# A change to a kernel

A Trainium2 kernel in Tile for eight cores. Each change is traced through the code before it is run; then its result is given, and at the end why.

## The inputs

From the reference program:

~~~python
D_MODEL = 1024
BATCH = 1
SEQ = 256
DEPTH = 2
DEC_BATCH = 1
DEC_SEQ = 512
PAST_LEN = 128
GRID_W = 64
HEAD_DIM = 64
AXIAL_DIM = HEAD_DIM // 2
GQA_HEADS = 8
GQA_KV_HEADS = 2
GQA_GROUP = GQA_HEADS // GQA_KV_HEADS
DIFF_HEADS = 4
DIFF_V_DIM = 2 * HEAD_DIM
GQA_Q = GQA_HEADS * HEAD_DIM
GQA_KV = GQA_KV_HEADS * HEAD_DIM
DIFF_QK = DIFF_HEADS * 2 * HEAD_DIM
DIFF_V = DIFF_HEADS * DIFF_V_DIM
MIX_WIDTH = GQA_Q + DIFF_V
IN_WIDTH = GQA_Q + 2 * GQA_KV + 2 * DIFF_QK + DIFF_V
SPLITS = (GQA_Q, GQA_Q + GQA_KV, GQA_Q + 2 * GQA_KV, GQA_Q + 2 * GQA_KV + DIFF_QK, GQA_Q + 2 * GQA_KV + 2 * DIFF_QK)
D_FF = ((8 * D_MODEL + 3 * 256 - 1) // (3 * 256)) * 256
ROPE_THETA = 10000.0
Q_BLOCK = 128
NORM_EPS = 1e-6
DIFF_NORM_EPS = 1e-5
kernel_name = "hybrid_gqa_axial_diffattn_encoder"
_drawn_inputs = setup_float32
def setup_float32(seed: int = 0) -> dict:
    key = jax.random.key(0)
    ks = jax.random.split(key, 18)
    f32 = jnp.float32
    def gain(k, shape):
        return 1.0 + 0.02 * jax.random.normal(k, shape, f32)
    return {
        "x_prompt": jax.random.normal(ks[0], (BATCH, SEQ, D_MODEL), f32),
        "x_sample": jax.random.normal(ks[1], (DEC_BATCH, DEC_SEQ, D_MODEL), f32),
        "w_in": jax.random.normal(ks[2], (DEPTH, D_MODEL, IN_WIDTH), f32) * D_MODEL ** -0.5,
        "w_out": jax.random.normal(ks[3], (DEPTH, MIX_WIDTH, D_MODEL), f32) * MIX_WIDTH ** -0.5,
        "attn_norm": gain(ks[4], (DEPTH, D_MODEL)),
        "gqa_q_norm": gain(ks[5], (DEPTH, HEAD_DIM)),
        "gqa_k_norm": gain(ks[6], (DEPTH, HEAD_DIM)),
        "diff_lambda_q1": 0.1 * jax.random.normal(ks[7], (DEPTH, HEAD_DIM), f32),
        "diff_lambda_k1": 0.1 * jax.random.normal(ks[8], (DEPTH, HEAD_DIM), f32),
        "diff_lambda_q2": 0.1 * jax.random.normal(ks[9], (DEPTH, HEAD_DIM), f32),
        "diff_lambda_k2": 0.1 * jax.random.normal(ks[10], (DEPTH, HEAD_DIM), f32),
        "diff_sub_norm": gain(ks[11], (DEPTH, DIFF_V_DIM)),
        "ffn_norm": gain(ks[12], (DEPTH, D_MODEL)),
        "w_gate_up": jax.random.normal(ks[13], (DEPTH, D_MODEL, 2 * D_FF), f32) * D_MODEL ** -0.5,
        "w_down": jax.random.normal(ks[14], (DEPTH, D_FF, D_MODEL), f32) * D_FF ** -0.5,
        "final_norm": gain(ks[15], (D_MODEL,)),
    }
def setup_float32(seed=0):
    import zlib
    import numpy as np
    out = dict(_drawn_inputs(seed))
    spreads = {}
    factors = {'gqa_q_norm': 8.0,
     'gqa_k_norm': 8.0,
     'diff_lambda_q2': 4.136,
     'diff_sub_norm': 3.656,
     'ffn_norm': 3.2,
     'final_norm': 2.842}
    for name, (base, spread) in spreads.items():
        noise = np.random.default_rng([zlib.crc32(name.encode()), seed]).standard_normal(out[name].shape)
        drawn = base * np.exp(spread * noise) if base else spread * noise
        out[name] = __import__('jax').numpy.asarray(drawn.astype(out[name].dtype))
    for name, factor in factors.items():
        out[name] = (out[name] * factor).astype(out[name].dtype)
    return out
def setup_inputs():
    return {k: jnp.asarray(v).astype(jnp.bfloat16) for k, v in setup_float32(0).items()}
~~~

## The kernel

This version passes the check below.

~~~python
import math
import numpy as np
from concourse import mybir
import concourse.bass as bass
from concourse.replica_groups import get_cc_xor_peer_info
BF = mybir.dt.bfloat16
FH = mybir.dt.float16
F32 = mybir.dt.float32
AF = mybir.ActivationFunctionType
OP = mybir.AluOpType
AX = mybir.AxisListType
ET = mybir.EngineType
G8 = [list(range(8))]
D = 1024
FF = 352
KS = (128, 128, 96)
NT = (32, 64)
EXPSET = "natural_log_exp_and_others"
def input_shard_spec():
    c = ("core_a", "core_b", "hbm")
    return {
        "x_prompt": (None, c, None),
        "x_sample": (None, c, None),
        "w_down": (None, c, None),
    }
def _angles(pos, dim):
    inv = 10000.0 ** (-np.arange(0, dim, 2, dtype=np.float64) / dim)
    a = pos.astype(np.float64)[:, None] * inv[None, :]
    return np.cos(a), np.sin(a)
def _tables():
    out = np.zeros((128, 2, 768), np.float32)
    for o, n in ((0, 512), (512, 256)):
        t = np.arange(n)
        rc, rs = _angles(t // 64, 32)
        cc, cs = _angles(t % 64, 32)
        tc, ts = _angles(t, 64)
        out[0:64, 0, o:o + n] = np.concatenate([rc, rc, cc, cc], 1).T
        out[0:64, 1, o:o + n] = np.concatenate([-rs, rs, -cs, cs], 1).T
        out[64:128, 0, o:o + n] = np.concatenate([tc, tc], 1).T
        out[64:128, 1, o:o + n] = np.concatenate([-ts, ts], 1).T
    return out.astype(np.float16)
def _mats():
    m = np.zeros((128, 3, 128), np.float16)
    m[:, 0] = np.eye(128)
    for d in range(64):
        m[d, 1, d ^ 16] = 1
        m[64 + d, 1, 64 + (d ^ 32)] = 1
    m[0:64, 2, 0:64] = 1
    return m
def kernel(tc, ins, outs):
    nc = tc.nc
    tab_d = nc.inline_tensor(_tables(), name="rope_tab")
    mat_d = nc.inline_tensor(_mats(), name="mat_tab")
    V, S, P, T = nc.vector, nc.scalar, nc.gpsimd, nc.tensor
    with tc.sbuf_pool(name="cst", bufs=1) as cst, tc.sbuf_pool(name="rcv", bufs=1) as rcv, \
            tc.sbuf_pool(name="act", bufs=1) as act, tc.psum_pool(name="ps", bufs=1) as pp:
        B = [pp.tile([128, 512], F32, name=f"B{i}") for i in range(8)]
        RX = {}
        for s in range(2):
            n = NT[s]
            RX["h", s] = rcv.tile([128, 8, 8, n], FH, name=f"rx_h{s}")
            RX["od", s] = rcv.tile([128, 8, n], FH, name=f"rx_od{s}")
            RX["og", s] = rcv.tile([128, 4, n], FH, name=f"rx_og{s}")
            for hf in range(2):
                RX["y", s, hf] = rcv.tile([128, 8, 4, n], BF, name=f"rx_y{s}{hf}")
        for s in range(2):
            RX["out", s] = rcv.tile([NT[s], 8, D], BF, name=f"rx_out{s}")
        with tc.collective(replica_groups=G8, shared_outs=[t[:] for t in RX.values()], sems=42) as cc, \
                tc.manual_schedule(engines={ET.PE, ET.Activation, ET.DVE, ET.Pool, ET.SP}):
            sem_at = [0]
            def send(dst, src, pattern, kind="rearrange", local=None, **kw):
                sem = cc.sems[sem_at[0]]
                sem_at[0] += 1
                inc = cc.remote_dma_broadcast_einops(dst, src, remote_sem=sem, local_sem=local, sizes=kw or None, **{kind: pattern})
                done.append(cc.wait_inc(sem, inc, acquire=[dst]))
            done = []
            open_ = [None]
            def gate(inst, on):
                tc.add_manual_dep(inst.ins, on.ins.name, mybir.DependencyInfo(mybir.DependencyClass.Sync, mybir.DependencyReason.DATA), reason="pace")
            x_tok = cst.tile([96, D], BF, name="x_tok")
            rows = (slice(64, 96), slice(0, 64))
            nc.sync.dma_start(out=x_tok[rows[1], :], in_=ins["x_sample"][0])
            nc.sync.dma_start(out=x_tok[rows[0], :], in_=ins["x_prompt"][0])
            mats = cst.tile([128, 3, 128], FH, name="mats")
            nc.scalar.dma_start(out=mats[:], in_=mat_d[:, :, :])
            gv2 = cst.tile([4, 128], BF, name="gv2")
            V.memset(gv2[:], 1.0)
            nc.scalar.dma_start(out=gv2[0:2, 0:64], in_=ins["gqa_q_norm"][:, :])
            nc.scalar.dma_start(out=gv2[2:4, 0:64], in_=ins["gqa_k_norm"][:, :])
            S.preload_act_table_set(EXPSET)
            pid = nc.sync.partition_id()
            ones = cst.tile([128, 128], BF, name="ones")
            V.memset(ones[:], 1.0)
            hot = cst.tile([128, 512], BF, name="hot")
            V.memset(hot[:], 0.0)
            def warm(n, bank):
                for _ in range(n):
                    T.matmul(bank[:], ones[:], hot[:], start=True, stop=True)
            gva = cst.tile([16, 128], BF, name="gva")
            nc.gpsimd.dma_start(out=gva[:], in_=ins["attn_norm"][:, :].rearrange("l (k p) -> (l k) p", p=128))
            gv = cst.tile([26, 128], BF, name="gv")
            nc.gpsimd.dma_start(out=gv[0:16, :], in_=ins["ffn_norm"][:, :].rearrange("l (k p) -> (l k) p", p=128))
            nc.gpsimd.dma_start(out=gv[16:24, :], in_=ins["final_norm"][:].rearrange("(k p) -> k p", p=128))
            nc.gpsimd.dma_start(out=gv[24:26, :], in_=ins["diff_sub_norm"][:, :])
            w_qk = [cst.tile([128, 8, 256], BF, name=f"w_qk{l}") for l in range(2)]
            w_v = [cst.tile([128, 8, 192], BF, name=f"w_v{l}") for l in range(2)]
            w_out = [cst.tile([128, 4, D], BF, name=f"w_out{i}") for i in range(2)]
            w_g = [cst.tile([128, 8, FF], BF, name=f"w_g{l}") for l in range(2)]
            w_u = [cst.tile([128, 8, FF], BF, name=f"w_u{l}") for l in range(2)]
            w_d = [cst.tile([128, 3, D], BF, name=f"w_d{l}") for l in range(2)]
            kv = (pid & 4) * 16
            dv_ = (pid & 6) * 64
            def ld_win(l, on=None, part=(0, 6)):
                r = ins["w_in"][l].rearrange("(k p) f -> p k f", p=128)
                for i, (dst, off, w) in enumerate((
                        (w_qk[l][:, :, 0:64], pid * 64, 64), (w_qk[l][:, :, 64:128], pid * 64 + 768, 64),
                        (w_qk[l][:, :, 128:192], kv + 512, 64), (w_qk[l][:, :, 192:256], pid * 64 + 1280, 64),
                        (w_v[l][:, :, 0:64], kv + 640, 64), (w_v[l][:, :, 64:192], dv_ + 1792, 128))):
                    if not part[0] <= i < part[1]:
                        continue
                    i_ = nc.sync.dma_start(out=dst, in_=r[:, :, bass.ds(off, w)])
                    if i == part[0] and on is not None:
                        gate(i_, on)
            def ld_gu(l, on=None):
                for o, w in ((0, w_g), (2816, w_u)):
                    i = nc.sync.dma_start(out=w[l][:], in_=ins["w_gate_up"][l, :, bass.ds(pid * FF + o, FF)].rearrange("(k p) f -> p k f", p=128))
                    if o == 0 and on is not None:
                        gate(i, on)
            def ld_wout(l, on):
                i = nc.sync.dma_start(out=w_out[1][:], in_=ins["w_out"][l, 512:1024, :].rearrange("(k p) f -> p k f", p=128))
                gate(i, on)
                for r in range(8):
                    nc.sync.dma_start(out=w_out[0][r * 16:(r + 1) * 16, :, :],
                                      in_=ins["w_out"][l, r * 64:r * 64 + 64, :].rearrange("(a b) f -> b a f", b=16))
            def ld_wd(l, on=None):
                i = nc.sync.dma_start(out=w_d[l][:, 0:2, :], in_=ins["w_down"][l, 0:256, :].rearrange("(k p) f -> p k f", p=128))
                if on is not None:
                    gate(i, on)
                nc.sync.dma_start(out=w_d[l][0:96, 2, :], in_=ins["w_down"][l, 256:352, :])
            base = cst.tile([128, 2, 768], FH, name="base")
            nc.sync.dma_start(out=base[:], in_=tab_d[:, :, :])
            ld_win(0, part=(0, 4))
            idf, perm = mats[:, 0, :], mats[:, 1, :]
            idb = cst.tile([128, 128], BF, name="idb")
            V.tensor_copy(idb[:], idf)
            blk = cst.tile([128, 128], BF, name="blk")
            V.tensor_copy(blk[:], mats[:, 2, :])
            eps6 = cst.tile([128, 1], F32, name="eps6")
            V.memset(eps6[:], 1e-6)
            eps5 = cst.tile([128, 1], F32, name="eps5")
            V.memset(eps5[:], 1e-5)
            epsr = cst.tile([128, 1], F32, name="epsr")
            V.memset(epsr[:], 1.0)
            V.memset(epsr[0:64, :], 1e-6)
            one1 = cst.tile([128, 1], F32, name="one1")
            V.memset(one1[:], 1.0)
            Vs = cst.tile([128, 6, 194], FH, name="Vs")
            V.memset(Vs[:, :, 0:1], 1.0)
            V.memset(Vs[:, :, 193:194], 1.0)
            Qt = {s: cst.tile([128, 8 * NT[s]], FH, name=f"Qt{s}") for s in range(2)}
            Kt = {}
            for s in range(2):
                for kind in range(2):
                    Kt[s, kind] = cst.tile([128, 8 * NT[s]], FH, name=f"Kt{s}{kind}")
                    z = slice(0, 64) if kind else slice(64, 128)
                    V.memset(Kt[s, kind][z, :], 0.0)
            for i in range(3):
                V.memset(act.tile([128, 128], FH, name=f"ot{i}")[:], 0.0)
            xT = [cst.tile([128, 8, n], F32, name=f"xT{n}") for n in NT]
            scr = [act.tile([128, 512], F32, name=f"scr{i}") for i in range(6)]
            mark = {}
            for s in range(2):
                P.memset(RX["out", s][:, 1:8, :], 0.0)
            def to_rank0():
                arrive = [cc.sems[sem_at[0] + i] for i in range(2)]
                left = [cc.sems[sem_at[0] + 2 + i] for i in range(2)]
                sem_at[0] += 4
                total = sum(bin(get_cc_xor_peer_info(r, r).peer_dma_mask).count("1") for r in range(1, 8))
                for arm in tc.SwitchCoreId([ET.Pool], n=128):
                    r = arm.logical % 8
                    to = get_cc_xor_peer_info(arm.logical, r)
                    for s in (1, 0):
                        Y = RX["out", s]
                        if r:
                            cc.remote_dma(Y[:, r, :], Y[:, 0, :], remote_sem=arrive[s], local_sem=left[s], pid=to.peer_pid,
                                          routing_id=to.peer_routing_id, dma_engine_mask=to.peer_dma_mask)
                        else:
                            cc.wait_inc(arrive[s], total, acquire=[Y[:, 1:8, :]])
                    for s in (1, 0):
                        if r:
                            cc.wait_inc(left[s], bin(to.peer_dma_mask).count("1"), acquire_for_writing=[RX["out", s][:, 0, :]],
                                        block_collective=True)
            def store(s, on=None):
                with tc.If(pid == 0):
                    i = nc.sync.dma_start(out=outs[s][0].rearrange("(r p) f -> p r f", p=NT[s]), in_=RX["out", s][:])
                    if on is not None:
                        gate(i, on)
            def norm(s, g0, bank, src=None):
                n = NT[s]
                x = xT[s]
                sq = act.tile([128, 8, n], BF, name=f"nsq{s}")
                for hf in range(1 + s):
                    ks = slice(4 * hf, 4 * hf + 4) if s else slice(0, 8)
                    S.activation(sq[:, ks], x[:, ks] if src is None else src[:, ks], AF.Square)
                xg = scr[4 + s][:, 0:8 * n].rearrange("p (k l) -> p k l", k=8)
                V.tensor_tensor(xg, x[:] if src is None else src, gT[:, g0:g0 + 8].unsqueeze(2).to_broadcast([128, 8, n]), OP.mult)
                yield
                for k in range(8):
                    T.matmul(bank[:, 0:n], ones[:], sq[:, k, :], start=(k == 0), stop=(k == 7))
                rr = act.tile([128, n], F32, name=f"nr{s}")
                S.activation(rr[:], bank[:, 0:n], AF.Ln, bias=eps6[:], scale=1.0 / D)
                S.activation(rr[:], rr[:], AF.Exp, scale=-0.5)
                h = act.tile([128, 8, n], FH, name=f"nh{s}")
                rb = rr[:].unsqueeze(1).to_broadcast([128, 8, n])
                w = 2 if s else 8
                for q in range(0, 8, w):
                    ks = slice(q, q + w)
                    mark[s] = V.tensor_tensor(h[:, ks], xg[:, ks], rr[:].unsqueeze(1).to_broadcast([128, w, n]), OP.mult)
                    send(RX["h", s][:, ks], h[:, ks], "R p k l -> S p k R l", kind="repeat")
                yield
            def finish(s, bank, tps):
                n = NT[s]
                x = xT[s]
                sq = act.tile([128, 8, n], BF, name=f"nsq{s}")
                xg = act.tile([128, 8, n], FH, name=f"nh{s}")[:].bitcast(BF)
                for hf in range(2):
                    ks = slice(4 * hf, 4 * hf + 4)
                    S.activation(sq[:, ks], x[:, ks], AF.Square)
                    V.tensor_tensor(xg[:, ks], x[:, ks], gT[:, 32 + 4 * hf:36 + 4 * hf].unsqueeze(2).to_broadcast([128, 4, n]), OP.mult)
                    yield
                for k in range(8):
                    T.matmul(bank[0:n, 0:1], sq[:, k, :], ones[:, 0:1], start=(k == 0), stop=(k == 7))
                rr = act.tile([128, n], F32, name=f"nr{s}")[0:n, 0:1]
                S.activation(rr, bank[0:n, 0:1], AF.Ln, bias=eps6[0:n, :], scale=1.0 / D)
                S.activation(rr, rr, AF.Exp, scale=-0.5)
                for i in range(2):
                    tp = tps[i][:].bitcast(BF)[0:n, 0:512]
                    for k in range(4):
                        T.transpose(tp[:, k * 128:k * 128 + 128], xg[:, 4 * i + k, :], idb[:])
                    d = RX["out", s][:, 0, i * 512:(i + 1) * 512]
                    if i:
                        V.tensor_scalar(d, tp, rr, None, OP.mult)
                    else:
                        S.activation(d, tp, AF.Copy, scale=rr)
                yield
            def drain(g):
                for _ in g:
                    pass
            warm(8, B[7])
            xps = {}
            n1 = {}
            gT = cst.tile([128, 42], F32, name="gT")
            gps = B[0][:].bitcast(BF)
            for s in (1, 0):
                n = NT[s]
                xps[s] = B[5 if s else 6][:].bitcast(BF)[:, 0:8 * n].rearrange("p (k l) -> p k l", k=8)
                for k in range(8):
                    T.transpose(xps[s][:, k, :], x_tok[rows[s], k * 128:(k + 1) * 128], idb[rows[s], rows[s]])
                if s:
                    T.transpose(gps[:, 0:16], gva[:], idb[0:16, 0:16])
                    V.tensor_copy(gT[:, 0:16], gps[:, 0:16])
                n1[s] = norm(s, 0, B[2 - s], src=xps[s])
                next(n1[s])
                if s:
                    next(n1[s])
            next(n1[0])
            g4p = B[0][:].bitcast(BF)[:, 64:68]
            T.transpose(g4p, gv2[:], idb[0:4, 0:4])
            g4 = cst.tile([128, 4], FH, name="g4")
            V.tensor_copy(g4[:], g4p)
            T.matmul(B[4][:, 0:4], perm, g4[:], start=True, stop=True)
            gc = cst.tile([128, 2, 4], F32, name="gc")
            V.tensor_copy(gc[:, 0], g4[:])
            V.tensor_copy(gc[:, 1], B[4][:, 0:4])
            V.tensor_scalar(gc[:, :, 0:2], gc[:, :, 0:2], 0.125, None, OP.mult)
            warm(3, B[7])
            for s in (1, 0):
                V.tensor_copy(xT[s][:], xps[s])
            ld_win(0, mark[1], part=(4, 6))
            lamv = cst.tile([128, 4, 2, 64], BF, name="lamv")
            for i, nm in enumerate(("diff_lambda_q1", "diff_lambda_k1", "diff_lambda_q2", "diff_lambda_k2")):
                nc.sync.dma_start(out=lamv[:, i], in_=ins[nm][:, :].unsqueeze(0).to_broadcast([128, 2, 64]))
            TB = [cst.tile([128, 2, 3, 512], FH, name=f"TB{l}") for l in range(2)]
            def rope_tab(l):
                for p in range(2):
                    for qk in range(2):
                        for i in range(2):
                            g = gc[:, i, 2 * qk + l:2 * qk + l + 1]
                            if p:
                                V.tensor_scalar(TB[l][:, i, 2, qk * 256:qk * 256 + 256], base[:, i, 512:768], g, None, OP.mult)
                            else:
                                V.tensor_scalar(TB[l][:, i, qk, :], base[:, i, 0:512], g, None, OP.mult)
            rope_tab(0)
            nlam = cst.tile([128, 2], F32, name="nlam")
            gsub = cst.tile([128, 2], F32, name="gsub")
            def late_consts():
                gl = B[R[3]][:].bitcast(BF)[:, 0:26]
                T.transpose(gl, gv[:], idb[0:26, 0:26])
                V.tensor_copy(gT[:, 16:42], gl)
                lp = cst.tile([128, 2, 2, 64], F32, name="lp")
                V.tensor_tensor(lp[:, 0], lamv[:, 0], lamv[:, 1], OP.mult)
                V.tensor_tensor(lp[:, 1], lamv[:, 2], lamv[:, 3], OP.mult)
                ls = cst.tile([128, 2, 2], F32, name="ls")
                V.tensor_reduce(ls[:], lp[:], AX.X, OP.add)
                le = cst.tile([128, 2, 2], F32, name="le")
                S.activation(le[:], ls[:], AF.Exp)
                for l in range(2):
                    li = 0.8 - 0.6 * math.exp(-0.3 * l)
                    V.tensor_tensor(nlam[:, l:l + 1], le[:, 1, l:l + 1], le[:, 0, l:l + 1], OP.subtract)
                    V.tensor_scalar(nlam[:, l:l + 1], nlam[:, l:l + 1], -li, None, OP.add)
                    V.tensor_scalar(gsub[:, l:l + 1], gT[:, 40 + l:41 + l], 1.0 - li, None, OP.mult)
            def rope(l, ci, ps, rotb, ssb, outs_, b, raw_on_act):
                raw = act.tile([128, 512], FH, name=f"raw{b}")
                sq = act.tile([128, 512], BF, name=f"rsq{b}")
                if raw_on_act:
                    S.activation(raw[:], ps[:], AF.Copy)
                else:
                    V.tensor_copy(raw[:], ps[:])
                S.activation(sq[:], ps[:], AF.Square)
                yield
                T.matmul(rotb[:], perm, raw[:], start=True, stop=True)
                T.matmul(ssb[:], blk[:], sq[:], start=True, stop=True)
                yield
                t1 = act.tile([128, 512], FH, name=f"t1{b}")
                t2 = act.tile([128, 512], FH, name=f"t2{b}")
                rs = act.tile([128, 512], FH, name=f"rs{b}")
                ln = scr[b]
                P.tensor_tensor(t1[:], raw[:], TB[l][:, 0, ci, :], OP.mult)
                S.activation(ln[:], ssb[:], AF.Ln, bias=epsr[:], scale=1.0 / 64)
                V.tensor_tensor(t2[:], rotb[:], TB[l][:, 1, ci, :], OP.mult)
                yield
                S.activation(rs[:], ln[:], AF.Exp, scale=-0.5)
                V.tensor_tensor(t1[:], t1[:], t2[:], OP.add)
                for o, r, cs in outs_:
                    V.tensor_tensor(o, t1[r, cs], rs[r, cs], OP.mult)
                yield
            def qk_proj(l, s, which, bank):
                n8 = 8 * NT[s]
                for k in range(8):
                    i = T.matmul(bank, w_qk[l][:, k, which * 128:which * 128 + 128],
                                 RX["h", s][:, k].rearrange("p r l -> p (r l)"), start=(k == 0), stop=(k == 7))
                return i
            def v_proj(l, s, j, bank, jjs=(0, 1)):
                for jj in jjs:
                    for k in range(8):
                        T.matmul(bank[:, jj * 192:jj * 192 + 192],
                                 RX["h", s][:, k].rearrange("p r l -> p (r l)")[:, (j + jj) * 128:(j + jj) * 128 + 128],
                                 w_v[l][:, k, :], start=(k == 0), stop=(k == 7))
            def v_evac(s, j, bank, on_act):
                j0 = j + (0 if s else 4)
                src = bank[:, 0:384].rearrange("p (j f) -> p j f", j=2)
                if on_act:
                    S.activation(Vs[:, j0:j0 + 2, 1:193], src, AF.Copy)
                else:
                    V.tensor_copy(Vs[:, j0:j0 + 2, 1:193], src)
            def attention(l, R, tiles):
                st = {}
                n = len(tiles)
                for t in range(n + 3):
                    if t < n:
                        s, kind, i = tiles[t]
                        nk = 8 * NT[s]
                        sb = B[R[2 + t % 2]]
                        T.matmul(sb[:, 0:nk], Qt[s][:, i * 128:i * 128 + 128], Kt[s, kind][:], start=True, stop=True)
                        nm = act.tile([128, 1], FH, name=f"nm{t % 3}")
                        V.tensor_reduce(nm[:], sb[:, 0:nk], AX.X, OP.max, negate=True)
                        st[t] = nm
                    u = t - 1
                    if 0 <= u < n:
                        s, kind, i = tiles[u]
                        nk = 8 * NT[s]
                        tb = B[R[6 + u % 2]]
                        for j in range(nk // 128):
                            T.matmul(tb[:, j * 128:j * 128 + 128], Kt[s, kind][:, j * 128:j * 128 + 128],
                                     Qt[s][:, i * 128:i * 128 + 128], start=(j == 0), stop=False)
                        T.matmul(tb[:, 0:nk], st[u][:].to_broadcast([128, 128]),
                                 idf.unsqueeze(1).to_broadcast([128, nk // 128, 128]), start=False, stop=True)
                        pT = act.tile([128, 512], FH, name=f"pT{u % 3}")
                        S.activation(pT[:, 0:nk], tb[:, 0:nk], AF.Exp)
                        st[u] = pT
                    u = t - 2
                    if 0 <= u < n:
                        s, kind, i = tiles[u]
                        nj = NT[s] // 16
                        M = 128 if kind else 64
                        pv = B[R[u % 2]][:, 0:M + 1]
                        j0 = 0 if s else 4
                        vc = slice(65, 194) if kind else slice(0, 65)
                        for j in range(nj):
                            T.matmul(pv, st[u][:, j * 128:j * 128 + 128], Vs[:, j0 + j, vc], start=(j == 0), stop=(j == nj - 1))
                        sc, oc = (128, 0) if kind else (0, 1)
                        ri = act.tile([128, 1], F32, name=f"ri{u % 3}")
                        V.reciprocal(ri[:], pv[:, sc:sc + 1])
                        ot = act.tile([128, 128], FH, name=f"ot{u % 3}")
                        if s:
                            S.activation(ot[:, 0:M], pv[:, oc:oc + M], AF.Copy, scale=ri[:])
                        else:
                            V.tensor_scalar(ot[:, 0:M], pv[:, oc:oc + M], ri[:], None, OP.mult)
                        st[u] = ot
                    u = t - 3
                    if 0 <= u < n:
                        s, kind, i = tiles[u]
                        M = 128 if kind else 64
                        nj = NT[s] // 16
                        w = 8 * NT[s]
                        ob = B[R[5]][:].bitcast(FH)[:, 0 if kind else 512:][:, 0:w]
                        T.transpose(ob[:, i * 128:i * 128 + 128], st[u][:], idf)
                        if i == nj - 1:
                            o = act.tile([M, 8, NT[s]], FH, name=f"o{kind}{s}")
                            V.tensor_copy(o[:].rearrange("p r l -> p (r l)"), ob[0:M])
                            if kind:
                                send(RX["od", s][:], o[:], "R p S l -> S p R l")
                            else:
                                send(RX["og", s][:], o[:], "R (a b) S l -> S (R b) a l", a=4, b=16)
                    yield
            on = {}
            def combine(l, s, bank):
                n = NT[s]
                dv = RX["od", s][:].rearrange("p (h s) l -> p h s l", s=2)
                oc = act.tile([128, 4, n], FH, name=f"oc{s}")
                V.scalar_tensor_tensor(oc[:], dv[:, :, 1, :], nlam[:, l:l + 1], dv[:, :, 0, :], OP.mult, OP.add)
                osq = act.tile([128, 4, n], BF, name=f"osq{s}")
                S.activation(osq[:], oc[:], AF.Square)
                yield
                T.matmul(bank[:, 0:4 * n], ones[:], osq[:], start=True, stop=True)
                yield
                rd = act.tile([128, 4, n], F32, name=f"rd{s}")
                S.activation(rd[:], bank[:, 0:4 * n], AF.Ln, bias=eps5[:], scale=1.0 / 128)
                S.activation(rd[:], rd[:], AF.Exp, scale=-0.5)
                o_ = act.tile([128, 4, n], FH, name=f"on{s}")
                V.scalar_tensor_tensor(o_[:], oc[:], gsub[:, l:l + 1], rd[:], OP.mult, OP.mult)
                on[s] = o_
                yield
            def wout(l, s, bank):
                n = NT[s]
                wb = bank[:, 0:8 * n].rearrange("p (c l) -> p c l", c=8)
                for i in range(2):
                    if i:
                        yield
                    rows = on[s] if i else RX["og", s]
                    for c in range(8):
                        for k in range(4):
                            mark["wo"] = T.matmul(wb[:, c, :], w_out[i][:, k, c * 128:(c + 1) * 128], rows[:, k, :],
                                                  start=(i == 0 and c == 0 and k == 0), stop=(i == 1 and c == 7 and k == 3))
                for hf in range(1 + s):
                    ks = slice(4 * hf, 4 * hf + 4) if s else slice(0, 8)
                    V.tensor_tensor(xT[s][:, ks], xT[s][:, ks], wb[:, ks], OP.add)
                yield
            aT = act.tile([128, 3, 768], BF, name="aT")
            def swiglu(s, m, gp, up):
                n, N = KS[m], 8 * NT[s]
                e, p = scr[m % 2 if s else 2 + m % 2], scr[2 + m % 2 if s else m % 2]
                e, p = e[0:n, 0:N], p[0:n, 0:N]
                S.activation(e, gp, AF.Exp, scale=-1.0)
                S.activation(e, e, AF.Ln, bias=one1[0:n, :])
                S.activation(e, e, AF.Exp, scale=-1.0)
                c0 = 256 if s else 0
                V.tensor_tensor(p, e, gp, OP.mult)
                V.tensor_tensor(aT[0:n, m, c0:c0 + N], p, up, OP.mult)
            def gu_s(l, m, gb, ub):
                H = RX["h", 1]
                n = KS[m]
                kk = ((0, 2), (2, 4), (4, 6), (6, 8)) if m == 0 else ((0, 8),)
                for a, z in kk:
                    for w, b in ((w_g[l], gb), (w_u[l], ub)):
                        for k in range(a, z):
                            mark["gu"] = T.matmul(b[0:n, :], w[:, k, m * 128:m * 128 + n], H[:, k].rearrange("p r l -> p (r l)"),
                                                  start=(k == 0), stop=(k == 7))
                        yield
                swiglu(1, m, gb[0:n, :], ub[0:n, :])
            def gu_p(l, m, bank):
                n = KS[m]
                H = RX["h", 0]
                for i, w in enumerate((w_g[l], w_u[l])):
                    for k in range(8):
                        T.matmul(bank[0:n, i * 256:i * 256 + 256], w[:, k, m * 128:m * 128 + n],
                                 H[:, k].rearrange("p r l -> p (r l)"), start=(k == 0), stop=(k == 7))
                yield
                swiglu(0, m, bank[0:n, 0:256], bank[0:n, 256:512])
                yield
            def down(l, s, banks):
                N = 8 * NT[s]
                c0 = 256 if s else 0
                per = 1 if s else 2
                def mm(o, m):
                    q = (o % per) * 256
                    T.matmul(banks[o // per][:, q:q + N], w_d[l][0:KS[m], m, o * 128:o * 128 + 128], aT[0:KS[m], m, c0:c0 + N],
                             start=(m == 0), stop=(m == 2))
                first = range(0, 4 * per, per)
                for o in first:
                    for m in range(2):
                        mm(o, m)
                for hf in range(2):
                    ys = act.tile([128, 8, 4, NT[s]], BF, name=f"ys{s}{hf}")
                    for o in range(hf * 4, hf * 4 + 4):
                        for m in range(2 if o in first else 0, 3):
                            mm(o, m)
                        if o % per == per - 1:
                            c = o % 4 - per + 1
                            dst = ys[:, :, c:c + per, :]
                            src = banks[o // per][:].rearrange("p (c r l) -> p r c l", c=per, r=8)
                            if (o // per) % 2:
                                S.activation(dst, src, AF.Copy)
                            else:
                                V.tensor_copy(dst, src)
                    last = l == 1 and s == 0 and hf == 1
                    send(RX["y", s, hf][:], ys[:], "R p S c l -> S p R c l", local=cc.sems[41] if last else None)
                    if last:
                        open_[0] = ys
                    yield
            def rs_sum(s, banks):
                n = NT[s]
                for hf in range(2):
                    sv = banks[hf][:, 0:4 * n]
                    for r in range(8):
                        T.matmul(sv, idb[:], RX["y", s, hf][:, r].rearrange("p c l -> p (c l)"), start=(r == 0), stop=(r == 7))
                    xs = xT[s][:, hf * 4:hf * 4 + 4, :]
                    mark["rs"] = V.tensor_tensor(xs, xs, sv.rearrange("p (c l) -> p c l", c=4), OP.add)
                    yield
            R = [3, 0, 7, 4, 1, 2, 5, 6]
            tiles = [[(s, kind, i) for kind in (1, 0) for i in range(4 if s else 2)] for s in range(2)]
            ALL, TOP, BOT = slice(0, 128), slice(0, 64), slice(64, 128)
            rp = None
            for l in range(2):
                bk = lambda i: B[R[i]]
                w5, w2 = slice(0, 512), slice(256, 512)
                g = qk_proj(l, 1, 0, bk(0)[:])
                if l == 0:
                    ld_wout(0, g)
                    ld_gu(0)
                    ld_wd(0)
                    ld_win(1)
                rA = rope(l, 0, bk(0), bk(4), bk(5), [(Qt[1][:], ALL, w5)], 0, True)
                next(rA)
                if rp is not None:
                    next(rp)
                qk_proj(l, 1, 1, bk(1)[:])
                rB = rope(l, 1, bk(1), bk(6), bk(7), [(Kt[1, 1][BOT], BOT, w5), (Kt[1, 0][TOP], TOP, w5)], 1, False)
                next(rB)
                if rp is not None:
                    drain(rp)
                    np_ = norm(0, 8, bk(7))
                    next(np_)
                next(rA)
                v_proj(l, 1, 0, bk(2))
                if rp is not None:
                    drain(np_)
                next(rA)
                next(rB)
                next(rA)
                next(rB)
                next(rB)
                v_evac(1, 0, bk(2), True)
                v_proj(l, 1, 2, bk(3))
                v_evac(1, 2, bk(3), True)
                if l == 0:
                    late_consts()
                qk_proj(l, 0, 0, bk(0)[:, 0:256])
                qk_proj(l, 0, 1, bk(0)[:, 256:512])
                rP = rope(l, 2, bk(0), bk(4), bk(0), [(Qt[0][:], ALL, slice(0, 256)), (Kt[0, 1][BOT], BOT, w2),
                                                      (Kt[0, 0][TOP], TOP, w2)], 0, True)
                next(rP)
                as_ = attention(l, R, tiles[1])
                cs = combine(l, 1, bk(4))
                for t in range(11):
                    next(as_)
                    if t in (0, 1, 4):
                        next(rP)
                    if t == 8:
                        v_proj(l, 0, 0, bk(3), (0,))
                    if t == 9:
                        next(cs)
                        v_proj(l, 0, 0, bk(3), (1,))
                next(cs)
                ap = attention(l, R, tiles[0])
                next(ap)
                next(cs)
                ws = wout(l, 1, bk(4))
                next(ws)
                v_evac(0, 0, bk(3), False)
                next(ws)
                if l == 0:
                    ld_wd(1, mark["wo"])
                n2 = norm(1, 16 + 8 * l, bk(4))
                next(n2)
                next(ap)
                next(n2)
                for _ in range(2):
                    next(ap)
                    warm(2, bk(2))
                g0 = gu_s(l, 0, bk(6), bk(7))
                cp = combine(l, 0, bk(0))
                for t in range(3):
                    next(ap)
                    next(g0)
                    if l == 0 and t == 0:
                        ld_gu(1, mark["gu"])
                    next(g0)
                next(cp)
                drain(g0)
                g1 = gu_s(l, 1, bk(2), bk(3))
                next(g1)
                next(cp)
                next(cp)
                drain(g1)
                drain(wout(l, 0, bk(0)))
                if l == 0:
                    ld_wout(1, mark["gu"])
                n2p = norm(0, 16 + 8 * l, bk(0))
                next(n2p)
                g2 = gu_s(l, 2, bk(1), bk(4))
                next(g2)
                drain(n2p)
                drain(g2)
                if l == 0:
                    rope_tab(1)
                    drain(down(l, 1, [bk(6), bk(7), bk(2), bk(3), bk(1), bk(4), bk(6), bk(7)]))
                    drain(gu_p(l, 0, bk(2)))
                    drain(rs_sum(1, [bk(0), bk(5)]))
                    nn = norm(1, 8, bk(0))
                    next(nn)
                    g1 = gu_p(l, 1, bk(3))
                    next(g1)
                    next(nn)
                    drain(g1)
                    drain(gu_p(l, 2, bk(1)))
                    drain(nn)
                    drain(down(l, 0, [bk(4), bk(6), bk(7), bk(5)]))
                    R = [R[i] for i in (2, 3, 1, 4, 6, 7, 5, 0)]
                    rp = rs_sum(0, [bk(7), bk(6)])
                else:
                    ds = down(l, 1, [bk(6), bk(7), bk(2), bk(3), bk(1), bk(4), bk(7), bk(2)])
                    next(ds)
                    drain(gu_p(l, 0, bk(5)))
                    drain(ds)
                    drain(gu_p(l, 1, bk(0)))
                    drain(gu_p(l, 2, bk(6)))
                    drain(rs_sum(1, [bk(3), bk(5)]))
                    fs = finish(1, bk(3), (bk(5), bk(6)))
                    next(fs)
                    next(fs)
                    drain(down(l, 0, [bk(1), bk(4), bk(7), bk(2)]))
                    drain(fs)
                    warm(2, bk(3))
                    rp = rs_sum(0, [bk(0), bk(1)])
                    fp = finish(0, bk(4), (bk(7), bk(2)))
                    for _ in range(2):
                        next(rp)
                        next(fp)
                    warm(1, bk(3))
                    drain(fp)
                    to_rank0()
                    cc.wait_inc(cc.sems[41], P.remote_dma_broadcast_local_sem_inc, acquire_for_writing=[open_[0][:]],
                                block_collective=True)
                    settle = nc.sync.nop()
                    for i in done:
                        gate(settle, i)
                    store(1)
                    store(0)
~~~

## The check

Each version is built for the chip and then run in the instruction-level simulator with its race detector on. The run must end, and the outputs must be finite and agree with the reference within bounds. A version can fail by a data race, a semaphore race, a deadlock, NaN or inf, wrong values, a read of memory that it has not written, or a refusal by the build. The simulator fills memory that was never written with NaN and refuses most reads of bytes that still belong to an earlier tile. Tile gives a tile its slot at its first write; tiles of one tag take their slots in the order in which the code first writes them, while other ready work may be reordered; a deadlock over slots is found when the kernel is built.

## Change 1, to the kernel above

~~~diff
--- before.py
+++ after.py
@@ -293,8 +293,8 @@
             rope_tab(0)
             nlam = cst.tile([128, 2], F32, name="nlam")
             gsub = cst.tile([128, 2], F32, name="gsub")
-            def late_consts():
-                gl = B[R[3]][:].bitcast(BF)[:, 0:26]
+            def late_consts(bank):
+                gl = bank[:].bitcast(BF)[:, 0:26]
                 T.transpose(gl, gv[:], idb[0:26, 0:26])
                 V.tensor_copy(gT[:, 16:42], gl)
                 lp = cst.tile([128, 2, 2, 64], F32, name="lp")
@@ -317,15 +317,15 @@
                 else:
                     V.tensor_copy(raw[:], ps[:])
                 S.activation(sq[:], ps[:], AF.Square)
+                t1 = act.tile([128, 512], FH, name=f"t1{b}")
+                P.tensor_tensor(t1[:], raw[:], TB[l][:, 0, ci, :], OP.mult)
                 yield
                 T.matmul(rotb[:], perm, raw[:], start=True, stop=True)
                 T.matmul(ssb[:], blk[:], sq[:], start=True, stop=True)
                 yield
-                t1 = act.tile([128, 512], FH, name=f"t1{b}")
                 t2 = act.tile([128, 512], FH, name=f"t2{b}")
                 rs = act.tile([128, 512], FH, name=f"rs{b}")
                 ln = scr[b]
-                P.tensor_tensor(t1[:], raw[:], TB[l][:, 0, ci, :], OP.mult)
                 S.activation(ln[:], ssb[:], AF.Ln, bias=epsr[:], scale=1.0 / 64)
                 V.tensor_tensor(t2[:], rotb[:], TB[l][:, 1, ci, :], OP.mult)
                 yield
@@ -334,9 +334,8 @@
                 for o, r, cs in outs_:
                     V.tensor_tensor(o, t1[r, cs], rs[r, cs], OP.mult)
                 yield
-            def qk_proj(l, s, which, bank):
-                n8 = 8 * NT[s]
-                for k in range(8):
+            def qk_proj(l, s, which, bank, ks=range(8)):
+                for k in ks:
                     i = T.matmul(bank, w_qk[l][:, k, which * 128:which * 128 + 128],
                                  RX["h", s][:, k].rearrange("p r l -> p (r l)"), start=(k == 0), stop=(k == 7))
                 return i
@@ -518,7 +517,7 @@
                     mark["rs"] = V.tensor_tensor(xs, xs, sv.rearrange("p (c l) -> p c l", c=4), OP.add)
                     yield
             R = [3, 0, 7, 4, 1, 2, 5, 6]
-            tiles = [[(s, kind, i) for kind in (1, 0) for i in range(4 if s else 2)] for s in range(2)]
+            tiles = [(s, kind, i) for s in (1, 0) for kind in (1, 0) for i in range(4 if s else 2)]
             ALL, TOP, BOT = slice(0, 128), slice(0, 64), slice(64, 128)
             rp = None
             for l in range(2):
@@ -534,84 +533,80 @@
                 next(rA)
                 if rp is not None:
                     next(rp)
-                qk_proj(l, 1, 1, bk(1)[:])
-                rB = rope(l, 1, bk(1), bk(6), bk(7), [(Kt[1, 1][BOT], BOT, w5), (Kt[1, 0][TOP], TOP, w5)], 1, False)
-                next(rB)
+                qk_proj(l, 1, 1, bk(1)[:], range(4))
                 if rp is not None:
                     drain(rp)
                     np_ = norm(0, 8, bk(7))
                     next(np_)
+                qk_proj(l, 1, 1, bk(1)[:], range(4, 8))
+                rB = rope(l, 1, bk(1), bk(6), bk(7), [(Kt[1, 1][BOT], BOT, w5), (Kt[1, 0][TOP], TOP, w5)], 1, False)
+                next(rB)
                 next(rA)
-                v_proj(l, 1, 0, bk(2))
                 if rp is not None:
                     drain(np_)
                 next(rA)
+                v_proj(l, 1, 0, bk(2), (0,))
                 next(rB)
                 next(rA)
+                v_proj(l, 1, 0, bk(2), (1,))
                 next(rB)
                 next(rB)
                 v_evac(1, 0, bk(2), True)
                 v_proj(l, 1, 2, bk(3))
                 v_evac(1, 2, bk(3), True)
-                if l == 0:
-                    late_consts()
+                as_ = attention(l, R, tiles)
                 qk_proj(l, 0, 0, bk(0)[:, 0:256])
+                next(as_)
                 qk_proj(l, 0, 1, bk(0)[:, 256:512])
                 rP = rope(l, 2, bk(0), bk(4), bk(0), [(Qt[0][:], ALL, slice(0, 256)), (Kt[0, 1][BOT], BOT, w2),
                                                       (Kt[0, 0][TOP], TOP, w2)], 0, True)
                 next(rP)
-                as_ = attention(l, R, tiles[1])
                 cs = combine(l, 1, bk(4))
-                for t in range(11):
+                for t in range(1, 11):
                     next(as_)
-                    if t in (0, 1, 4):
+                    if t in (1, 2, 4):
                         next(rP)
+                    if t == 5 and l == 0:
+                        late_consts(bk(4))
+                    if t in (7, 8):
+                        v_proj(l, 0, 0, bk(4), (t - 7,))
                     if t == 8:
-                        v_proj(l, 0, 0, bk(3), (0,))
+                        v_evac(0, 0, bk(4), False)
                     if t == 9:
                         next(cs)
-                        v_proj(l, 0, 0, bk(3), (1,))
                 next(cs)
-                ap = attention(l, R, tiles[0])
-                next(ap)
+                next(as_)
                 next(cs)
                 ws = wout(l, 1, bk(4))
                 next(ws)
-                v_evac(0, 0, bk(3), False)
+                next(as_)
                 next(ws)
-                if l == 0:
-                    ld_wd(1, mark["wo"])
+                next(as_)
                 n2 = norm(1, 16 + 8 * l, bk(4))
                 next(n2)
-                next(ap)
+                warm(2, bk(2))
+                next(as_)
                 next(n2)
-                for _ in range(2):
-                    next(ap)
-                    warm(2, bk(2))
-                g0 = gu_s(l, 0, bk(6), bk(7))
-                cp = combine(l, 0, bk(0))
-                for t in range(3):
-                    next(ap)
-                    next(g0)
-                    if l == 0 and t == 0:
-                        ld_gu(1, mark["gu"])
-                    next(g0)
+                cp = combine(l, 0, bk(2))
+                wp = wout(l, 0, bk(0))
                 next(cp)
-                drain(g0)
-                g1 = gu_s(l, 1, bk(2), bk(3))
-                next(g1)
+                next(wp)
                 next(cp)
                 next(cp)
-                drain(g1)
-                drain(wout(l, 0, bk(0)))
-                if l == 0:
-                    ld_wout(1, mark["gu"])
+                next(wp)
                 n2p = norm(0, 16 + 8 * l, bk(0))
                 next(n2p)
-                g2 = gu_s(l, 2, bk(1), bk(4))
-                next(g2)
+                g0 = gu_s(l, 0, bk(6), bk(7))
+                for i in range(4):
+                    next(g0)
+                    if i == 0 and l == 0:
+                        ld_gu(1, mark["gu"])
+                        ld_wd(1)
+                        ld_wout(1, mark["wo"])
                 drain(n2p)
-                drain(g2)
+                drain(g0)
+                drain(gu_s(l, 1, bk(2), bk(3)))
+                drain(gu_s(l, 2, bk(1), bk(4)))
                 if l == 0:
                     rope_tab(1)
                     drain(down(l, 1, [bk(6), bk(7), bk(2), bk(3), bk(1), bk(4), bk(6), bk(7)]))
~~~

### Trace

1. Hunks in order.
 - `late_consts(bank)`: the gain transpose moves from `B[R[3]]` to a bank argument.
 - `rope`: `t1` and its Pool multiply move before the first `yield`.
 - `qk_proj`: gains `ks`; `n8` goes.
 - `tiles`: one flat list of 12 (sample 8, prompt 4) replaces two lists.
 - Layer body: K projection of the sample split around `drain(rp)`; `v_proj` of the sample split; one `as_` over 12 tiles with one step taken before the K projection of the prompt; rP steps at loop t 1, 2, 4; `late_consts(bk(4))` at t 5; prompt V in `bk(4)` at 7 and 8; combine/wout of the prompt in `bk(2)`/`bk(0)`, now before the gate/up work; the weight loads regrouped.

2. `rope` early multiply. `P.tensor_tensor(t1[:], raw[:], TB[l][:, 0, ci, :], OP.mult)` reads `raw`, written just above, and `TB[l]`, written by `rope_tab(0)` before layer 0 and `rope_tab(1)` before layer 1. All operands are in SBUF, so Pool may read them. For rP, b = 0 reuses rA's `t1`; rA has had four `next` calls by then, so its last read of `t1` is already issued. Tile orders the rewrite after it.

3. Split K projection. k 0..3 goes into `bk(1)` with start at k = 0, then k 4..7 with stop at 7. Between them in layer 1 come `drain(rp)`, on `bk(7)` and `bk(6)`, and the first step of `norm(0, 8, ...)`, which runs no matmul. Does anything clear `bk(1)`'s bits midway? No: a `first_mm` clears only its own bank, as the Trainium skill's PSUM page states, and `bk(1)` is not among those written. The norm's later sum in `bk(7)` is drained before rB's second step writes `ssb` there.

4. Attention trips. n = 12, so the generator has 15 steps, 0..14. The calls are one before the loop, ten in `range(1, 11)`, and four after: 15, and step 14 does u = 11. Sends: `od` sample at u = 3 (step 6), `og` sample at u = 7 (step 10), `od` prompt at u = 9 (step 12), `og` prompt at u = 11 (step 14). `combine(l, 1)` starts after step 9, `wout(l, 1)` after step 11; prompt combine and wout start after step 14. Every receive precedes its reader.

5. Banks of an attention step: `sb` uses R[2], R[3]; `tb` uses R[6], R[7]; `pv = B[R[u % 2]][:, 0:M + 1]` uses R[0], R[1]; `ob` uses R[5]. What else is live in R[0] while `pv` runs? rP is built as `rope(l, 2, bk(0), bk(4), bk(0), ...)`: `ps` and `ssb` are both `bk(0)`, `rotb` is `bk(4)`.

6. rP against `pv`, by hand.
 - Before the loop: attention step 0, then `next(rP)` number 1 copies and squares `bk(0)`.
 - t = 1: attention step 1 (u = t - 2 = -1, no `pv`), then `next(rP)` number 2: `T.matmul(ssb[:], blk[:], sq[:], ...)` fills all 512 columns of `bk(0)`.
 - t = 2: `next(as_)` comes first. Step 2 has u = 2 - 2 = 0: tile (1, 1, 0), kind 1, M = 128, `pv = B[R[0]][:, 0:129]`, four matmuls, the first with start. Only afterwards does `next(rP)` number 3 issue `S.activation(ln[:], ssb[:], AF.Ln, bias=epsr[:], scale=1.0 / 64)`.
 
 So columns 0..128 of the sum of squares are replaced by `pv` before the Ln reads them.

7. Is some order saving the old value? The code order on PE puts the `pv` matmuls after the `ssb` matmul, and the dependency tracking makes the Ln, traced later, follow the `pv` write. Both name the same tile B, so there is no unordered access and no refused read; it is an orderly read of the wrong data. The earlier body took rP at t 0, 1, 4, hence the Ln at t = 1, ahead of the first `pv` at t = 2. The shift by one step removed exactly that margin.

8. What value is read? `pv` for kind 1 multiplies by `Vs[:, j0 + j, 65:194]`: columns 0..127 are unnormalised weighted sums of projected V, of both signs, and column 128 is the positive row sum. On partitions 0..63 `epsr` is 1e-6, so the Ln argument is pv/64 + 1e-6, negative wherever pv is below about -6.4e-5. The weights are exponentials whose largest is about 1, and the V entries come from random normal weights on normalised rows, so roughly half of 64 x 128 entries are negative. Ln of a negative gives NaN.

9. Does it reach an output? `rs` = Exp(-0.5 * NaN) is NaN; `Qt[0][:]` is written for ALL rows, so prompt queries 0..127 carry NaN on partitions 0..63. Scores with `Kt[0, 0]` take them directly; with `Kt[0, 1]` zero times NaN is NaN too. At step 8 the prompt scores, then Exp, PV and the sends, spread it to the cores that own queries 0..127. `wout` puts it in the prompt's `xT`, hence `outs[0]`.

10. Remaining places. `late_consts(bk(4))` at t = 5 follows rP's read of `rotb` at t = 2 and precedes `nlam`'s first read at t = 9. Prompt V: two groups of 192 columns in `bk(4)` at t 7 and 8, evacuated at t = 8, first read by `pv` u = 8 at step 10; `combine` writes `bk(4)` only after the loop.

11. `wout(l, 1, bk(4))` is split around step 12, which touches no R[4]. `wout(l, 0, bk(0))` is split around `combine` in `bk(2)`, after attention ends. `on[0]` is set by the third `next(cp)` before its second half. `ld_wout(1, mark["wo"])` is gated on the prompt's last wout matmul. These close.

12. Cross-core reuse of `RX["h", s]`: the FFN norm sends only after `od` and `og` from all cores, and those depend on each core's Q, K and V reads of the old `h`. No new race appears.

13. Forecast: the one fault is `pv` overwriting `ssb` in `bk(0)` at t = 2, certain on every schedule and in layer 0. Negative PV sums enter the Ln, so NaN should appear on the way and in the prompt output, before any value comparison. Merely finite wrong values would need the Ln to return something finite for negative arguments.

Verdict before the run: it produces NaN or inf (chance of passing: 3 in 100).

### Result

The version produced NaN or inf.

~~~text
concourse.bass_interp.WorkerFailure: Worker process crashed during simulation: 1 (exit code 1), 2 (exit code 1), 3 (exit code 1), 6 (exit code 1), 7 (exit code 1), 8 (exit code 1)
Worker 1 raised bass_rust.NonfiniteError: dt.float32@B3_109_set:[[512, 128], [1, 512]]_acted has 4065 nan elements, 6.20269775390625%
(The other workers' errors are in this exception's `raised`, and on stderr.)
~~~

## Trying a fix

Step 6 found it, and step 8 predicts the count: B3 is `bk(0)` in layer 0, and 4065 NaN is about half of 64 x 128. A repair must trace rP's third step before attention step 2; hoisting its calls over `next(as_)` keeps the banks and also mends layer 1.

~~~diff
--- before.py
+++ after.py
@@ -564,7 +564,7 @@
                 cs = combine(l, 1, bk(4))
                 for t in range(1, 11):
-                    next(as_)
                     if t in (1, 2, 4):
                         next(rP)
+                    next(as_)
                     if t == 5 and l == 0:
                         late_consts(bk(4))
~~~

The Ln at t = 2 now precedes the first `pv` matmul in `bk(0)`, so Tile makes that write wait for the read. rP still takes four steps, the last at t = 4, well before the prompt scores of step 8. No bank, tile or send changes. The remaining risk is a later fault that the NaN hid, in the moved prompt V projection, combine or output projection; their banks and cross-core orders close by hand. Chance of passing: 88 in 100.

The patched version passed the check.

The run confirms that the fault is gone and that nothing it hid fails; the patched version was not run on a chip. It cures the fault: the Ln reads the sum before `pv` rewrites the bank. "A repair must trace rP's third step" first is too strong, since `ssb` in `bk(5)`, which `ob` first writes at step 3, would also do. The hoists at t = 1 and 4 add order that the fault does not need.

## Why change 1 failed

The rule comes from the code: a bank must be read before another user rewrites it, and Tile keeps the order in which the code names the two. The passing kernel also put `ssb` in `bk(0)`, but stepped rP at t in (0, 1, 4), so its Ln came ahead of the first `pv`.

On a chip the harm would be real (not run): whatever Ln returns for a negative input, `rs` would be computed from `pv` and the prompt's queries would be wrong.

The trace in hindsight. The forecast was right. Step 6 decided it, by running t = 1 and t = 2 with the three `next(rP)` calls, and step 8 gave the size of the damage.

Step 3 is false in one detail: "`drain(rp)`, on `bk(7)` and `bk(6)`". `rs_sum` yields after each half, so the earlier `next(rp)` already did `bk(7)` and the drain does `bk(6)` only. Its conclusion that `bk(1)` is untouched still holds.

The first result bears out that Ln of the overwritten bank gives NaN in the simulator, on which step 8 rested without a page. That run stopped too early to test steps 10 to 12; the patched version keeps the code they describe, and its pass shows no second fault.

To carry over. When interleaved generators are shifted by a step, rerun the trips and check, for whatever one generator keeps in a bank across a yield, that no other code overwrites it, or clears the bits of a sum still open, before its last use.
